# A change to a kernel

A Trainium2 kernel in raw Bass. Each change is traced through the code before it is run; then its result is given, and at the end why.

## The inputs

From the reference program:

~~~python
D_MODEL = 1024
BATCH = 1
SEQ = 256
DEPTH = 1
N_HEADS = 8
QK_NOPE_DIM = 64
QK_ROPE_DIM = 32
V_HEAD_DIM = 64
Q_LORA_RANK = 256
KV_LORA_RANK = 256
ROPE_THETA = 10000.0
ATTN_WIDTH = N_HEADS * V_HEAD_DIM
Q_BLOCK = 128
FOURIER_GROUPS = 8
FOURIER_GROUP_DIM = 64
FOURIER_WIDTH = FOURIER_GROUPS * FOURIER_GROUP_DIM
N_BRANCHES = 2
N_EXPERT_GROUPS = 4
EXPERTS_PER_GROUP = 8
N_EXPERTS = N_EXPERT_GROUPS * EXPERTS_PER_GROUP
TOP_K_INNER = 2
D_EXPERT = 256
N_ADA = 6
EPS = 1e-6
IN_SIZES = (Q_LORA_RANK, KV_LORA_RANK, QK_ROPE_DIM, FOURIER_WIDTH, N_BRANCHES * D_MODEL)
IN_SPLITS = tuple(int(v) for v in np.cumsum(IN_SIZES)[:-1])
IN_COLS = int(sum(IN_SIZES))
DEPTH_2 = 2
GRID_W = 64
CTX_LEN = 256
HEAD_DIM = 64
NA_HEADS = D_MODEL // 2 // HEAD_DIM
NA_WIN_ROWS = 8
NA_WIN_COLS = 16
DIFF_HEAD_DIM = 64
DIFF_V_DIM = 2 * DIFF_HEAD_DIM
DIFF_HEADS = D_MODEL // 2 // DIFF_V_DIM
NA_WIDTH = NA_HEADS * HEAD_DIM
DIFF_QK_WIDTH = DIFF_HEADS * 2 * DIFF_HEAD_DIM
N_MOD = 9
def setup_inputs(seed=0):
    out = dict(first_inputs(seed))
    for name, value in second_inputs(seed + 1).items():
        if name != "x":
            out[name + "_2"] = value
    return out
def setup_inputs(seed=0):
    import zlib
    import numpy as np
    out = dict(_drawn_inputs(seed))
    spreads = {}
    factors = {'g_norm_mix': 8.0,
     'g_q_lat': 8.0,
     'g_kv_lat': 8.0,
     'b_gates': 8.0,
     'g_norm_ffn': 2.821,
     'b_router_group': 6.133,
     'b_router_expert': 8.0,
     'na_rpb_2': 6.134}
    for name, (base, spread) in spreads.items():
        noise = np.random.default_rng([zlib.crc32(name.encode()), seed]).standard_normal(out[name].shape)
        drawn = base * np.exp(spread * noise) if base else spread * noise
        out[name] = __import__('jax').numpy.asarray(drawn.astype(out[name].dtype))
    for name, factor in factors.items():
        out[name] = (out[name] * factor).astype(out[name].dtype)
    return out
~~~

## The kernel

This version passes the check below. Parts that the changes do not touch are left out, as marked.

~~~python
import concourse.bass as bass
from concourse import mybir
from contextlib import ExitStack
import numpy as np
P = 128
D = 1024
KD = D // P
S = 256
TB = S // P
EPS = 1e-6
H1, NOPE, ROPE, VD = 8, 64, 32, 64
QKD = NOPE + ROPE
# ... lines 13 to 16 left out
FU = 256
D_FF = 2816
FF_UNITS = D_FF // FU
# ... lines 20 to 24 left out
PAGE = 2048
SLOTS = 3
# ... lines 27 to 38 left out
for _name, _c in (("win_q", 1), ("win_kv", 1), ("win_f", 2), ("win_g", 8), ("uq", 1), ("uk", 1),
                  ("uv", 1), ("br", 4), ("wout", 4), ("moe", NEXP * UNIT_PAGES), ("ctx_ff", FF_UNITS * UNIT_PAGES),
# ... lines 41 to 53 left out
for _name, _c in (("first", 8), ("gates", 13), ("moe", 25), ("ctx_ff", FF_UNITS), ("ff00", FF_UNITS),
# ... lines 55 to 61 left out
for _a, _b in ((0, 8), (2, 9)):
    MOD_SWAP[MOD_AT["ctx_ff"] + _a], MOD_SWAP[MOD_AT["ctx_ff"] + _b] = MOD_AT["ctx_ff"] + _b, MOD_AT["ctx_ff"] + _a
# ... lines 64 to 69 left out
assert len(MOD_UNITS) == MOD_AT["ctx_ff"] - MOD_AT["moe"]
assert MOD_AT["ctx_ff"] + 6 == (MOD0 + 40) // 2 and 2 * MOD_AT["ff11"] >= MOD1 + 64
def build(nc, pages, mpages, acts, vecs, mbias, small):
# ... lines 73 to 75 left out
    with ctx:
# ... lines 77 to 79 left out
        def sem(name):
            if name not in sems:
                sems[name] = ctx.enter_context(nc.semaphore(name))
            return sems[name]
        raw = sb("raw", [P, SLOTS, PAGE])
        W6 = sb("W6", [P, 2 * SLOTS, PAGE], f32r)
        WH, WL = W6[:, 0:SLOTS, :], W6[:, SLOTS:2 * SLOTS, :]
        mraw = sb("mraw", [P, MSLOTS, PAGE])
        MACC = sb("MACC", [P, 2, 2, FU])
        HT = sb("HT", [P, KD, S])
        CT = sb("CT", [P, KD, S])
        YH = sb("YH", [P, KD, S], f32r)
        YL = sb("YL", [P, KD, S], f32r)
        YC2 = sb("YC2", [P, 2, KD, S], f32r)
        YCH, YCL = YC2[:, 0], YC2[:, 1]
# ... lines 95 to 124 left out
        ST = sb("ST", [P, 32])
# ... lines 126 to 128 left out
        def reg(off, *dims, parts=P):
            n = int(np.prod(dims))
            v = R[0:parts, off:off + n]
# ... lines 132 to 172 left out
        def expert_raw(u, part):
            return XRf if (u, part) == (1, 1) else raw[:, LANDED[u, part] % SLOTS, :]
        def expert_in(u, part):
# ... lines 176 to 178 left out
            return sem(f"expert_page_in_{n % SLOTS}"), 16 * (n // SLOTS + 1)
# ... lines 180 to 193 left out
        def down_page(u):
            return reg(6144, PAGE) if u % 2 == 0 else XRf if u < 4 * NE8 else reg(4096, PAGE)
# ... lines 196 to 211 left out
        FIRST = {0: first_view(mraw[:, 0, :]), 2: first_view(mraw[:, 1, :]), 4: reg(6400, KD, FU), 6: reg(8448, KD, FU),
                 1: reg(0, KD, FU), 3: reg(2048, KD, FU), 5: CT[:], 7: first_view(raw[:, SLOTS - 1, :])}
        ROWS = [reg(5376 + FU * j, FU, parts=1) for j in range(4)]
# ... lines 215 to 218 left out
        slot = [sem(f"page_in_{i}") for i in range(SLOTS)]
        mslot = [sem(f"mod_page_in_{i}") for i in range(MSLOTS)]
        s_hi = sem("page_hi")
        s_lo = sem("page_lo")
# ... lines 223 to 248 left out
        def tile(name, n, banks, reader, page=None, own=None, free=None):
            for i in range(n):
                ends = page(i) if callable(page) else None if page is None else page + i
                if own is not None:
                    ready = own
                elif ends is None:
                    done[0] += 1
                    ready = (s_tile, done[0])
                else:
                    ready = (s_page, ends + 1)
                if free is not None:
# ... lines 260 to 264 left out
                tiles[name, i] = (b, ready, rel)
                order.append((name, i))
        PA = {name: at - (MOE_PAGES if at > PAGE_AT["moe"] else 0) for name, at in PAGE_AT.items()}
# ... lines 268 to 277 left out
        tile("kv", 1, (1,), "dve", PA["win_kv"])
# ... lines 279 to 306 left out
        for half in range(2):
            for kind in range(2):
                for q in (2 * half, 2 * half + 1):
                    tile(f"br{'af'[kind]}{q}", 1, ((2, 3), (4, 5))[kind][q % 2:q % 2 + 1], "dve",
                         page=BR_AT + 2 * half + kind if q % 2 else None)
# ... lines 312 to 319 left out
        sums("acc_ctx", PA["ctx_ff"] + FF_UNITS * UNIT_PAGES - 1)
# ... lines 321 to 383 left out
        def opened(pe, name, i=0):
            if prev_free[name, i] is not None:
                pe.wait_ge(*prev_free[name, i])
            return bank(name, i)
# ... lines 388 to 407 left out
        FIRST_OF = {"moe": 1, "ctx_ff": 2, "ff00": 4, "ff01": 7, "ff10": 8, "ff11": 10}
# ... lines 409 to 411 left out
        MID_NORM = {"ctx_ff": ((1, "ss3"), (3, "ss4")), "ff00": ((2, "ss5"),), "ff01": (), "ff10": (), "ff11": ()}
        ONE, BOTH = (1,), (1, 2)
        PASSES, _u = {}, 0
        for name, n, src, acc, parts in (
                ("ctx_ff", FF_UNITS, "yc", "acc_ctx", ((1, (ONE, BOTH)), (1, (BOTH, ONE)), (1, (ONE, BOTH)), (1, (BOTH, ONE)),
# ... lines 417 to 441 left out
        def _(sp):
            def page(p, i=0):
                if p >= SLOTS:
                    sp.wait_ge(s_lo, i * 2 * UNIT_PAGES + (p + 1 - SLOTS))
                src = MIX_ORDER[p] if p in MIX_ORDER and isinstance(i, int) else \
                    MID_ORDER[p] if p in MID_ORDER and isinstance(i, int) else \
                    i * 2 * UNIT_PAGES + p + (MOE_PAGES if p >= PA["ctx_ff"] else 0)
                sp.dma_start(raw[:, p % SLOTS, :], pages[src]).then_inc(slot[p % SLOTS], 16)
# ... lines 450 to 459 left out
            for p in range(1, PA["moe"]):
                if p == SLOTS - 1:
# ... lines 462 to 468 left out
                if p == SLOTS - 1:
# ... lines 470 to 479 left out
            def group_page(j):
                return nc.values_load(GI[0:1, GSLOTS - 1 - j:GSLOTS - j], engines=[mybir.EngineType.SP], min_val=PAGE_AT["moe"],
                                      max_val=PAGE_AT["moe"] + (NG - 1) * NE8 * UNIT_PAGES,
                                      skip_runtime_bounds_check_because="the group's number is held to the last one on the chip")
# ... lines 484 to 486 left out
            sp.wait_ge(s_lo, PA["ctx_ff"])
            for u in range(NUNIT + 1):
                if u < NUNIT:
                    for part in range(2):
                        if (u, part) != (1, 1) and LANDED[u, part] >= SLOTS:
                            sp.wait_ge(*low_done(*LAND[LANDED[u, part] - SLOTS]))
# ... lines 493 to 504 left out
            for name in ("ctx_ff", "ff00", "mixer", "ff01", "ff10", "cin", "ff11"):
# ... lines 506 to 523 left out
                    units(sp, PASSES[name][5], unit)
        @block.gpsimd
        def _(pool):
            def rest(p, i=0):
                pool.wait_ge(s_hi, i * SLOTS + (p + 1))
                nc.gpsimd.tensor_tensor(WL[:, p % SLOTS, :], raw[:, p % SLOTS, :], WH[:, p % SLOTS, :].bitcast(f32),
                                        ALU.subtract).then_inc(s_lo, 1)
            chain = [0]
            def link(ins):
                chain[0] += 1
                ins.then_inc(sem("pool_chain"), 1)
                pool.wait_ge(sem("pool_chain"), chain[0])
            p_ = nc.gpsimd
            pool.wait_ge(sem("in_pos"), 32)
            link(p_.tensor_copy(AK[:, 0, :], POSI))
            link(p_.tensor_scalar(ANG[:, 0, :], AK[:, 0, :], INVF[:, 0:1], None, ALU.mult))
            link(p_.tensor_copy(ANG[:, 1, :], ANG[:, 0, :]))
            MAGIC = 1.5 * 2.0 ** 23
            link(p_.tensor_scalar(AK[:, 0, :], ANG[:, 0, :], 1.0 / (2.0 * np.pi), 0.25, ALU.mult, ALU.add))
            link(p_.tensor_scalar(AK[:, 1, :], ANG[:, 1, :], 1.0 / (2.0 * np.pi), None, ALU.mult))
            link(p_.tensor_scalar(AK, AK, MAGIC, None, ALU.add))
            link(p_.tensor_scalar(AK, AK, MAGIC, None, ALU.subtract))
            two_pi = 2.0 * np.pi
            parts = []
            left = two_pi
            for scale in (2.0 ** 5, 2.0 ** 13, 2.0 ** 21):
                part = np.round(left * scale) / scale
                parts.append(float(part))
                left -= part
            parts.append(float(np.float32(left)))
            for part in parts:
                link(p_.tensor_scalar(CSA, AK, -part, None, ALU.mult))
                link(p_.tensor_tensor(ANG, ANG, CSA, ALU.add))
            link(p_.tensor_scalar(ANG[:, 0, :], ANG[:, 0, :], float(np.pi / 2), None, ALU.add))
            PI = float(np.nextafter(np.float32(np.pi), np.float32(0)))
            p_.tensor_scalar(ANG, ANG, PI, -PI, ALU.min, ALU.max).then_inc(sem("ang"), 1)
            def ring(p0, n):
                with pool.Fori(0, n // SLOTS) as i:
                    for q in range(SLOTS):
# ... lines 563 to 569 stand in the diff
            for u in range(2, NUNIT):
                for part in range(2):
                    if (u, part) not in BY_POOL:
                        continue
                    pool.wait_ge(s_mhi, 2 * u + part + 1)
                    if u < NUNIT - 1:
                        p_.tensor_tensor(PAIRL[u % 2][:, part].rearrange("p k n -> p (k n)"), expert_raw(u, part),
                                         PAIRH[u % 2][:, part, :].bitcast(f32), ALU.subtract).then_inc(s_mlo, 1)
                        continue
                    for h, low in enumerate(low_parts(u, part)):
                        half = slice(h * PAGE // 2, (h + 1) * PAGE // 2)
                        last = p_.tensor_tensor(low.rearrange("p k n -> p (k n)"), expert_raw(u, part)[:, half],
                                                PAIRH[u % 2][:, part, half].bitcast(f32), ALU.subtract)
                    last.then_inc(s_mlo, 1)
            pool.wait_ge(s_gu, NUNIT)
            ring(PA["ctx_ff"], RPAGES - PA["ctx_ff"])
        @block.tensor
        def _(pe):
            mm = nc.tensor.matmul
            def mm3(out, w, x, start, stop):
                mm(out, w[0], x[0], start=start, stop=False, skip_group_check=True)
                mm(out, w[0], x[1], start=False, stop=False, skip_group_check=True)
                return mm(out, w[1], x[0], start=False, stop=stop, skip_group_check=True)
            def mm3x(out, x, w, start, stop):
                mm(out, x[0], w[0], start=start, stop=False, skip_group_check=True)
                mm(out, x[1], w[0], start=False, stop=False, skip_group_check=True)
                return mm(out, x[0], w[1], start=False, stop=stop, skip_group_check=True)
            def arrived(p, i=0):
                pe.wait_ge(s_lo, i * 2 * UNIT_PAGES + (p + 1))
                return WH[:, p % SLOTS, :], WL[:, p % SLOTS, :]
            def shaped(pair, pattern, **sizes):
                return [x.rearrange(pattern, **sizes) for x in pair]
            def mod_product(m, i=0, nv=1):
                pe.wait_ge(s_macc, i * 2 + (m + 1))
                if m:
                    pe.wait_ge(s_modev, i * 2 + m)
                for b in range(2):
                    for vi in range(nv):
                        last = mm(PS[MODB][:, S + 2 * b + vi:S + 2 * b + vi + 1], MACC[:, m % 2, vi, b * P:(b + 1) * P],
                                  ONES[:, 0:1], start=True, stop=True, skip_group_check=True)
                last.then_inc(s_modp, 1)
            def norm_chunk(n, c):
                ps = opened(pe, f"ss{n}") if c == 0 else bank(f"ss{n}")
                pe.wait_ge(s_sq, NCH * n + c + 1)
                for k in (2 * c, 2 * c + 1):
                    last = mm(ps[:, 0:S], ONES[:], XR[:, k, :], start=(k == 0), stop=(k == KD - 1), skip_group_check=True)
                if c == NCH - 1:
                    last.then_inc(s_tile, 1)
            def norm(n):
                for c in range(NCH):
                    norm_chunk(n, c)
            def y_ready(n, k=KD - 1):
                pe.wait_ge(s_y, KD * SPLITS[n] + k + 1)
            def first_page(n, ps, x, w):
                return tile_page(ps, x, w, lambda k: pe.wait_ge(s_yf, KD * n + k + 1), lambda k: y_ready(n, k))
            def tile_page(ps, x, w, high, low):
                for k in range(KD):
                    high(k)
                    for h in range(2):
                        o = ps[:, h * S:(h + 1) * S]
                        mm(o, w(0, k, h), x[0][:, k, :], start=(k == 0 and h == 0), stop=False, skip_group_check=True)
                        mm(o, w(1, k, h), x[0][:, k, :], start=False, stop=False, skip_group_check=True)
                    low(k)
                    for h in range(2):
# ... lines 634 to 646 stand in the diff
                    last.then_inc(s_page, 1)
                return last
            Y, YC = (YH, YL), (YCH, YCL)
            def ff_pass(name, norm_of, between=()):
                p0, u0, n, src, acc, parts = PASSES[name]
                x = OPERANDS[src]
                tail = TAIL[name] if name in TAIL else None
                before(acc)
                for b in GU:
                    rel = last_read[b]
                    if rel is not None:
                        pe.wait_ge(*rel)
                def unit(u, i, vectors):
                    p, U = p0 + UNIT_PAGES * u, u0 + u
                    for j in range(2):
                        w = shaped(arrived(p + j, i), "p (k g n) -> p k g n", k=KD, g=2)
                        pe.wait_ge(s_hid, i * 4 + (2 * U + j + 1))
                        if u == 0 and j == 0:
                            first_page(norm_of, PS[GU[j]], x, lambda a, k, g: w[a][:, k, g, :]).then_inc(s_page, 1)
                            if name == "ctx_ff":
                                last_scatter()
                            continue
                        for g in range(2):
                            for k in range(KD):
                                last = mm3(PS[GU[j]][:, g * S:(g + 1) * S], [a[:, k, g, :] for a in w],
                                           [a[:, k, :] for a in x], k == 0, k == KD - 1)
                        last.then_inc(s_page, 1)
                    if vectors:
                        for at_unit, ss in MID_NORM[name]:
                            if u >= at_unit:
                                pe.wait_ge(*tiles[ss, 0][2])
                        mod_product(MOD_AT[name] + u - 1, i, len(vectors[1]))
                    w = shaped(arrived(p + 2, i), "p (j n) -> p j n", j=2)
                    def down(b, j):
                        if u == 0 and j == 0 and b % 2 == 0:
                            opened(pe, acc, b // 2)
                        return mm3(PS[ACC[b // 2]][:, (b % 2) * S:(b % 2 + 1) * S],
                                   [a[:, j, b * P:(b + 1) * P] for a in w], (HH[:, j, :], HL[:, j, :]),
                                   u == 0 and j == 0 and b % 2 == 0, True)
# ... lines 686 to 692 left out
                    if u == n - 1 and tail is not None:
# ... lines 694 to 697 left out
                last_read.clear()
                for b in range(8):
                    last_read[b] = None
                for key in order:
                    if key[0] == name:
                        break
                    last_read[tiles[key][0]] = tiles[key][2]
            pe.wait_ge(sem("ones"), 1)
            def row_sum(j):
                pe.wait_ge(sem(f"first_in_{BY_PE[j]}"), 16)
                for k in range(KD):
                    last = mm(PS[1 + j][0:1, 0:FU], CA[:, k, 0:1], FIRST[BY_PE[j]][:, k, :], start=(k == 0), stop=(k == KD - 1))
                last.then_inc(sem("row_summed"), 1)
            def row_turn(j):
                pe.wait_ge(sem("row_copied") if j < 3 else sem("last_row_copied"), j + 1 if j < 3 else 1)
                for b in range(2):
                    c = S + 2 * BY_PE[j] + b
                    last = mm(PS[MODB][:, c:c + 1], ROWS[j][:, b * P:(b + 1) * P], ONES[0:1, 0:1], start=True, stop=True,
                              skip_group_check=True)
                return last
            def column_sum(j):
                pe.wait_ge(sem("first_summed"), j + 1)
                for b in range(2):
                    c = S + 2 * BY_DVE[j] + b
                    mm(PS[MODB][:, c:c + 1], MACC[:, j // 2, j % 2, b * P:(b + 1) * P], ONES[:, 0:1], start=True, stop=True,
                       skip_group_check=True)
            pe.wait_ge(sem("silu_c"), 1)
            row_sum(0)
            row_sum(1)
            norm(0)
            row_sum(2)
            column_sum(0)
            column_sum(1)
            row_turn(0)
            row_turn(1)
            row_sum(3)
            column_sum(2)
            row_turn(2)
            column_sum(3)
# ... lines 737 to 743 stand in the diff
            ps = opened(pe, "kr")
            for k in range(KD):
                last = mm(ps[NOPE:QKD, 0:S], WKR[:, k, :], XS[:, k, :], start=(k == 0), stop=(k == KD - 1))
            last.then_inc(s_tile, 1)
            ps = opened(pe, "sslat")
            pe.wait_ge(sem("lat_sq"), 2)
            for t in range(2):
                for k in range(KL):
                    last = mm(ps[:, t * S:(t + 1) * S], ONES[:], XR[:, t * KL + k, :], start=(k == 0), stop=(k == KL - 1))
            last.then_inc(s_tile, 1)
            mod_product(9)
            linear(PA["win_f"], opened(pe, "f", 0), Y)
            linear(PA["win_f"] + 1, opened(pe, "f", 1), Y)
            ps = opened(pe, "rotk")
            pe.wait_ge(sem("kr_sin"), 1)
            mm(ps[NOPE:QKD, 0:S], ROTA[NOPE:QKD, NOPE:QKD], KS[NOPE:QKD, :], start=True, stop=True).then_inc(s_tile, 1)
            def gate(q):
                linear(G_AT[q], opened(pe, f"g{q}"), Y)
            def up_query(t):
                w = shaped([a[:, 0:KL * H1 * QKD] for a in arrived(UP_AT["uq"])], "p (k h n) -> p k h n", k=KL, h=H1)
                ps = opened(pe, f"qh{t}")
                for hh in range(2):
                    for k in range(KL):
                        last = mm3(ps[0:QKD, hh * S:(hh + 1) * S], [a[:, k, 2 * t + hh, :] for a in w],
                                   [a[:, k, :] for a in YC], k == 0, k == KL - 1)
                last.then_inc(s_tile if t < 3 else s_page, 1)
            def up_key(t):
                w = shaped([a[:, 0:KL * H1 * NOPE] for a in arrived(UP_AT["uk"])], "p (k h n) -> p k h n", k=KL, h=H1 // 2)
                ps = opened(pe, f"kh{t}")
                for hh in range(2):
                    for k in range(KL):
                        last = mm3(ps[:, hh * S:(hh + 1) * S], [a[:, k, 2 * t + hh, :] for a in w],
                                   [a[:, KL + k, :] for a in YC], k == 0, k == KL - 1)
                last.then_inc(s_tile if t < 1 else s_page, 1)
            def turn_query(t):
                ps = opened(pe, f"rot{t}")
                pe.wait_ge(sem("q_sin"), t + 1)
                mm(ps[NOPE:QKD, :], ROTA[NOPE:QKD, NOPE:QKD], QS[NOPE:QKD, 2 * t:2 * t + 2, :].rearrange("p a t -> p (a t)"),
# ... lines 782 to 793 left out
            w = shaped([a[:, 0:KL * H1 * VD] for a in arrived(UP_AT["uv"])], "p (k n) -> p k n", k=KL)
# ... lines 795 to 863 left out
            for half in range(2):
                for kind, x in ((0, [a[:, 0:4, :] for a in YC]), (1, [a[:, 4:8, :] for a in YC])):
                    if half == 0:
                        pe.wait_ge(*((sem("at_done"), 4), (sem("fo_done"), 2))[kind])
                    for q in (2 * half, 2 * half + 1):
                        ps = opened(pe, f"br{'af'[kind]}{q}")
                        last = linear(BR_AT + 2 * half + kind, ps, x, k_tiles=4, wcol=512, off=(q % 2) * S, inc=(q % 2 == 1))
                        if q % 2 == 0:
                            last.then_inc(s_tile, 1)
                if half == 0:
                    mod_product(18)
            for q in range(4):
                ps = opened(pe, "wout", q)
                if q == 0:
                    w = shaped(arrived(PA["wout"]), "p (k n) -> p k n", k=KD)
                    tile_page(ps, Y, lambda a, k, h: w[a][:, k, h * P:(h + 1) * P],
                              lambda k: pe.wait_ge(sem("merged"), k // 2 + 1), lambda k: None).then_inc(s_page, 1)
                else:
                    linear(PA["wout"] + q, ps, Y)
# ... lines 883 to 1065 left out
            ff_pass("ctx_ff", 2, (lambda: mid_norm("ctx_ff", 1, 3), lambda: None, lambda: mid_norm("ctx_ff", 3, 4)))
            ff_pass("ff00", 4, (lambda: None, lambda: mid_norm("ff00", 2, 5)))
            mod_product(MOD_AT["mixer"] - 1)
            linear(PA["proj_a"], opened(pe, "kac0"), YC, inc=False, ready=lambda k: y_ready(5, k)).then_inc(s_tile, 1)
            norm(6)
            linear(PA["proj_a"] + 1, opened(pe, "kac1"), YC, inc=False).then_inc(s_tile, 1)
            for q in range(2):
                linear(PA["proj_a"] + q, opened(pe, "kax", q), Y, ready=(lambda k: y_ready(6, k)) if q == 0 else None)
            def value(p, ps, x, inc):
                w = shaped(arrived(p), "p (k n) -> p k n", k=KD)
# ... lines 1076 to 1079 left out
                if inc is not None:
                    last.then_inc(inc, 1)
            value(VA_AT[0], opened(pe, "va0", 0), Y, None)
            value(VA_AT[0], opened(pe, "va0", 1), YC, s_page)
            mod_product(MOD_AT["mixer"])
            for q in range(2):
                linear(QA_AT[q], opened(pe, "qa", q), Y)
            mod_product(MOD_AT["mixer"] + 1)
            value(VA_AT[1], opened(pe, "va1x"), Y, s_tile)
# ... lines 1089 to 1129 left out
            def key2(i, c):
                last = linear(PA["proj_b"] + 2 + i, opened(pe, f"kb{'xc'[c]}{i}"), (Y, YC)[c], inc=(c == 1))
# ... lines 1132 to 1134 left out
            for q in range(2):
                linear(PA["proj_b"] + q, opened(pe, f"qb{q}"), Y)
# ... lines 1137 to 1145 left out
            value(PA["proj_b"] + 4, opened(pe, "vb0", 0), Y, None)
            value(PA["proj_b"] + 4, opened(pe, "vb0", 1), YC, s_page)
            value(PA["proj_b"] + 5, opened(pe, "vb1x"), Y, s_tile)
# ... lines 1149 to 1189 left out
            def out_half(q, half):
                w = shaped(arrived(PA["aout"] + q), "p (k n) -> p k n", k=KD)
                ps = opened(pe, "aout", q) if half == 0 else bank("aout", q)
                for b in range(2):
                    for k in range(4 * half, 4 * half + 4):
                        if half and q == 0 and b == 0:
                            pe.wait_ge(sem("sub_norm"), (k - 4) // 2 + 1)
                        last = mm3(ps[:, b * S:(b + 1) * S], [a[:, k, b * P:(b + 1) * P] for a in w],
                                   [a[:, k, :] for a in Y], k == 0 and b == 0, k == KD - 1)
                if half:
# ... lines 1200 to 1216 left out
            for q in range(4):
                ps = opened(pe, f"cg{q}")
                if q == 0:
                    w = shaped(arrived(PA["cin"]), "p (k n) -> p k n", k=KD)
                    first_page(9, ps, Y, lambda a, k, h: w[a][:, k, h * P:(h + 1) * P]).then_inc(s_page, 1)
                else:
                    linear(PA["cin"] + 2 * q, ps, Y)
                linear(PA["cin"] + 2 * q + 1, opened(pe, f"ch{q}"), Y)
                mod_product(MOD_AT["cin"] - 1 + q)
            for q in range(4):
                linear(PA["cin"] + 8 + q, opened(pe, "cb", q), Y)
                if 1 <= q < 3:
                    mod_product(MOD_AT["cin"] + 2 + q)
            for q in range(4):
                ps = opened(pe, "cout", q)
                if q == 0:
                    w = shaped(arrived(PA["cout"]), "p (k n) -> p k n", k=KD)
                    tile_page(ps, YC, lambda a, k, h: w[a][:, k, h * P:(h + 1) * P],
                              lambda k: pe.wait_ge(sem("bv_done"), k // 2 + 1), lambda k: None).then_inc(s_page, 1)
                else:
                    linear(PA["cout"] + q, ps, YC)
# ... lines 1238 to 1242 left out
        def _(act):
# ... lines 1244 to 1249 left out
            def free(ins, name, i=0):
                assert tiles[name, i][2][0] is s_fa or tiles[name, i][2][0] == s_fa
# ... lines 1252 to 1255 left out
            def norm_squares(n, source=None, page=None):
# ... lines 1257 to 1260 left out
                for c in range(NCH):
                    if source is not None:
                        act.wait_ge(s_fd, tiles[source, c][2][1])
                    f(XR[:, 2 * c:2 * c + 2, :], src[:, 2 * c:2 * c + 2, :], ACT.Square).then_inc(s_sq, 1)
                    if page is not None and c < NCH - 1:
# ... lines 1266 to 1272 left out
            def norm_scaled(n, ks=range(KD)):
                src, dst, _, _, sc, sh, vi = NORMS[n]
                if sh is None:
# ... lines 1276 to 1282 left out
            def split(p, i=0):
                if p >= SLOTS:
                    act.wait_ge(s_page, i * 2 * UNIT_PAGES + (p + 1 - SLOTS))
                act.wait_ge(slot[p % SLOTS], i * (2 * UNIT_PAGES // SLOTS * 16) + 16 * (p // SLOTS + 1))
                f(WH[:, p % SLOTS, :], raw[:, p % SLOTS, :], ACT.Copy).then_inc(s_hi, 1)
            at, cap = [0], [PA["ctx_ff"] - 1]
            def after(p):
                while at[0] <= min(p + SLOTS, cap[0]):
                    split(at[0])
                    at[0] += 1
            def ff_pass(name, between=()):
                p0, u0, n, src, acc, parts = PASSES[name]
                assert at[0] == p0 + SLOTS
                def unit(u, i, vectors):
                    p = p0 + UNIT_PAGES * u
                    for j in range(2):
                        act.wait_ge(s_page, i * 2 * UNIT_PAGES + (p + j + 1))
                        f(SIL[:, j, :], PS[GU[j]][:, 0:S], ACT.Silu).then_inc(s_silu, 1)
                        if p + j + SLOTS < RPAGES:
                            split(p + j + SLOTS, i)
                    if p + 2 + SLOTS < RPAGES and not (u == n - 1 and name in TAIL):
                        split(p + 2 + SLOTS, i)
                units(act, parts, unit, between)
                at[0] = p0 + UNIT_PAGES * n + SLOTS - (1 if name in TAIL else 0)
# ... lines 1307 to 1322 left out
            def row_copy(j):
                act.wait_ge(sem("row_summed"), j + 1)
                f(ROWS[j], PS[1 + j][0:1, 0:FU], ACT.Copy).then_inc(sem("row_copied"), 1)
# ... lines 1326 to 1328 left out
            after(PA["win_q"] - SLOTS)
            row_copy(2)
            after(PA["win_q"] + 1 - SLOTS)
# ... lines 1332 to 1339 left out
            ps = filled(act, "kv")
# ... lines 1341 to 1343 left out
            after(PA["win_kv"])
# ... lines 1345 to 1358 left out
            def exp1(h):
                act.wait_ge(sem("mx1"), h + 1)
                ps = bank(f"s{h}")
                for qb in range(TB):
                    c = 4 * (h % 2) + qb
                    last = soft_exp(PROB1[h % 3][:, qb, :], ps[:, qb * S:(qb + 1) * S], ST[:, c:c + 1], ST[:, c + 2:c + 3])
# ... lines 1365 to 1407 left out
            act.wait_ge(s_page, PA["ctx_ff"])
            gathered_hi(0, 0)
            def split_halves(part):
                act.wait_ge(*expert_in(0, part))
                for half in range(2):
                    cols = slice(half * PAGE // 2, (half + 1) * PAGE // 2)
                    f(PAIRH[0][:, part, cols], expert_raw(0, part)[:, cols], ACT.Copy)\
                        .then_inc(s_mhi if half else sem("expert_first_half_high"), 1)
# ... lines 1416 to 1450 left out
            after(PA["ctx_ff"] - SLOTS)
            hid_copy(NUNIT - 1)
            after(PA["ctx_ff"] - 1)
            out_copy(GSLOTS - 1)
            norm_squares(3, "acc_moe")
            ff_pass("ctx_ff", (state_norm, lambda: None, lambda: norm_result(4)))
# ... lines 1457 to 1478 left out
            f(ST[:, 24:25], EPSC[:, 0:1], ACT.Exp)
            for a in range(NA_N + 2):
                if a < NA_N:
                    act.wait_ge(sem("mx2"), a + 1)
                    c = 4 * (a % 2)
                    soft_exp(PROBA[:, a % 4, :], bank(f"sa{a}")[:, :], ST[:, c:c + 1], ST[:, c + 2:c + 3])\
# ... lines 1485 to 1503 left out
            def sub_root(t):
                f(ST[:, 16 + 4 * t:20 + 4 * t], filled(act, "sssub", t)[:, 0:4], ACT.Sqrt, bias=EPSC[:, 0:1], scale=1.0 / P)\
                    .then_inc(sem("sub_root"), 1)
            after(PA["proj_b"] + 4)
            for a in range(DF_N + 2):
                if a < DF_N:
                    for mp in range(2):
                        act.wait_ge(sem("mx3"), 2 * a + mp + 1)
                        c = 4 * (a % 2) + mp
                        soft_exp(PROBD[a % 3][:, mp, :], bank(f"sd{2 * a + mp}")[:, :], ST[:, c:c + 1], ST[:, c + 2:c + 3])\
# ... lines 1514 to 1549 left out
        def _(dve):
# ... lines 1551 to 1563 left out
            def mod_sum(m, vectors, i=0):
# ... lines 1565 to 1568 left out
                for k in range(KD):
                    if k:
                        dve.wait_ge(s_mx, i * 2 * (KD - 1) + ((KD - 1) * m + k))
                    for slot_v, vi in enumerate(vectors):
                        part, c = PS[MISC][:, slot_v * FU:(slot_v + 1) * FU], CA[:, k, vi:vi + 1]
# ... lines 1574 to 1580 left out
            def mod_take(m, i=0, nv=1):
                dve.wait_ge(s_modp, i * 2 + (m + 1))
                cols = (lambda x: x[:, bass.ds(i * 4 + 2 * m, 2), 0:nv]) if not isinstance(i, int) else \
                    (lambda x: x[:, 2 * mod_at(m):2 * mod_at(m) + 2, 0:nv])
                v.tensor_tensor(cols(MODT), PS[MODB][:, S:S + 4].rearrange("p (b v) -> p b v", v=2)[:, :, 0:nv], cols(MB),
# ... lines 1586 to 1596 left out
            def norm_low(n, q):
# ... lines 1598 to 1600 left out
                v.scalar_tensor_tensor(out=lo[:, q, :], in0=XR[:, q, :], scalar=MODT[:, sh + q, vi:vi + 1],
                                       in1=hi[:, q, :].bitcast(f32), op0=ALU.add, op1=ALU.subtract).then_inc(s_y, 1)
            def norm_head(n):
# ... lines 1604 to 1606 left out
                if sc is None:
# ... lines 1608 to 1623 left out
            def split(x, pair, k):
                link(v.tensor_copy(pair[0][:, k, :], x))
                return v.tensor_tensor(pair[1][:, k, :], x, pair[0][:, k, :].bitcast(f32), ALU.subtract)
# ... lines 1627 to 1640 left out
            def ff_pass(name, between=()):
# ... lines 1642 to 1644 left out
                def unit(u, i, vectors):
                    U = u0 + u
                    for j in range(2):
# ... lines 1648 to 1656 left out
                        v.tensor_tensor(HL[:, j, :], hid, HH[:, j, :].bitcast(f32), ALU.subtract).then_inc(s_hid, 1)
                    if vectors:
                        mod_take(MOD_AT[name] + u - 1, i, len(vectors[1]))
                        if MOD_AT[name] + u < NMODP and not (u == n - 1 and name in TAIL):
                            mod_sum(MOD_AT[name] + u, vectors[0], i)
                units(dve, parts, unit, between)
                hx[0] += steps * 2 * n
            hx = [0]
            v.memset(EPSC[:], EPS).then_inc(sem("eps"), 1)
            v.memset(SIL[:, 0, :], 0.0).then_inc(s_hid, 1)
            v.memset(SIL[:, 1, :], 0.0).then_inc(s_hid, 1)
            v.memset(MACC[:], 0.0)
            v.memset(ONES[:], 1.0).then_inc(sem("ones"), 1)
            dve.wait_ge(sem("ones"), 1)
            dve.wait_ge(sem("in_vecs"), 16)
            dve.wait_ge(sem("silu_c"), 1)
            for j, m in enumerate(BY_DVE):
                dve.wait_ge(sem(f"first_in_{m}"), 16)
                if j:
                    dve.wait_ge(sem("first_summed"), j)
                part = PS[MISC][:, 0:FU]
                for k in range(KD):
                    if k:
                        dve.wait_ge(s_mx, 2 * ((KD - 1) * j + k))
                    out = MACC[:, j // 2, j % 2, :] if k == KD - 1 else part
                    if k == 0:
                        last = v.tensor_scalar(out, FIRST[m][:, k, :], CA[:, k, 0:1], None, ALU.mult)
                    else:
                        last = v.scalar_tensor_tensor(out=out, in0=FIRST[m][:, k, :], scalar=CA[:, k, 0:1], in1=part,
                                                      op0=ALU.mult, op1=ALU.add)
                    if k < KD - 1:
                        last.then_inc(s_mx, 2)
                last.then_inc(sem("first_summed"), 1)
                if j == 2:
                    norm_coef(0)
            dve.wait_ge(sem("first_summed"), len(BY_DVE))
            v.memset(ST[:, 26:27], 0.0).then_inc(s_macc, len(FIRST))
            dve.wait_ge(sem("row_summed"), 4)
            v.tensor_copy(ROWS[3], PS[4][0:1, 0:FU]).then_inc(sem("last_row_copied"), 1)
            dve.wait_ge(sem("in_mb"), 16)
            dve.wait_ge(s_modp, len(FIRST))
# ... lines 1698 to 1703 stand in the diff
            ps = filled(dve, "kr")[NOPE:QKD, 0:S]
            v.tensor_tensor(QK[NOPE:QKD, 8, :], ps, CSA[NOPE:QKD, 0, :], ALU.mult).then_inc(sem("kr_cos"), 1)
            free(v.tensor_tensor(KS[NOPE:QKD, :], ps, CSA[NOPE:QKD, 1, :], ALU.mult), "kr")
            dve.wait_ge(*tiles["kr", 0][2])
            v.memset(ST[:, 28:29], 0.0).then_inc(sem("kr_sin"), 1)
            dve.wait_ge(*tiles["sslat", 0][2])
            link(v.reciprocal(RT[:], RT[:]))
            for half in range(2):
                name = ("q", "kv")[half]
                ps = filled(dve, name)
                for t in range(2):
                    g = vec(("g_q", "g_kv")[half], t)
                    o = ps[:, t * S:(t + 1) * S]
                    last = v.scalar_tensor_tensor(out=o, in0=o, scalar=g, in1=RT[:, half * S:(half + 1) * S],
                                                  op0=ALU.mult, op1=ALU.mult)
                link(last)
                k = slice(2 * half, 2 * half + 2)
                split(two(ps), OPERANDS["yc"], k).then_inc(sem("lat_n"), 1)
                dve.wait_ge(sem("lat_n"), half + 1)
                free(v.memset(ST[:, 27:28], 0.0), name)
            for q in range(2):
                free(v.tensor_copy(FT[:, 2 * q:2 * q + 2, :], two(filled(dve, "f", q))), "f", q)
            dve.wait_ge(sem("kr_cos"), 1)
            ps = filled(dve, "rotk")[NOPE:QKD, 0:S]
            free(v.tensor_tensor(KH[NOPE:QKD, :, :], ps.unsqueeze(1).broadcast_to([ROPE, H1, S]),
                                 QK[NOPE:QKD, 8:9, :].broadcast_to([ROPE, H1, S]), ALU.add), "rotk")
            def sines(t):
                ps = filled(dve, f"qh{t}")
                scale = float(QKD) ** -0.5
                k = slice(2 * t, 2 * t + 2)
                v.scalar_tensor_tensor(out=QS[NOPE:QKD, k, :], in0=two(ps)[NOPE:QKD], scalar=scale,
                                       in1=CSA[NOPE:QKD, 1:2, :].broadcast_to([ROPE, 2, S]), op0=ALU.mult, op1=ALU.mult)\
                    .then_inc(sem("q_sin"), 1)
                free(v.scalar_tensor_tensor(out=QK[:, k, :], in0=two(ps)[0:QKD], scalar=scale,
                                            in1=CSA[:, 0:1, :].broadcast_to([QKD, 2, S]), op0=ALU.mult, op1=ALU.mult), f"qh{t}")
            def turned(t):
                ps, k = filled(dve, f"rot{t}"), slice(2 * t, 2 * t + 2)
                dve.wait_ge(*tiles[f"qh{t}", 0][2])
                ins = v.tensor_tensor(QK[NOPE:QKD, k, :], two(ps)[NOPE:QKD], QK[NOPE:QKD, k, :], ALU.add)
# ... lines 1743 to 1763 left out
            v.memset(ST[:, 31:32], 0.0).then_inc(sem("rope1"), 1)
            mod_step(10, (0,))
            mod_step(11, (0,))
            def max1(h):
                ps = filled(dve, f"s{h}")
                c = 4 * (h % 2)
                v.tensor_reduce(ST[:, c:c + 2], two(ps), AX.X, ALU.max, negate=True).then_inc(sem("mx1"), 1)
            def norm1(h):
                c = 4 * (h % 2)
                dve.wait_ge(sem("exp1"), h + 1)
                link(v.reciprocal(ST[:, c + 2:c + 4], ST[:, c + 2:c + 4]))
                v.tensor_tensor(PROB1[h % 3], PROB1[h % 3],
                                ST[:, c + 2:c + 4].unsqueeze(2).broadcast_to([P, TB, S]), ALU.mult)\
# ... lines 1777 to 1799 left out
            v.memset(ST[:, 31:32], 0.0).then_inc(sem("at_done"), 4)
            mod_step(12, (0,))
            for t in range(2):
                free(split(two(filled(dve, "fs", t)), OPERANDS["yc"], slice(4 + 2 * t, 6 + 2 * t)), "fs", t)
            dve.wait_ge(*tiles["fs", 1][2])
            v.memset(ST[:, 30:31], 0.0).then_inc(sem("fo_done"), 2)
            link(v.tensor_scalar(LAMT[:, 5:6], vec("subln", 0), 1.0 - LAM_INIT, None, ALU.mult))
            dve.wait_ge(sem("lam_exp"), 1)
            link(v.tensor_tensor(LAMT[:, 4:5], LAMT[:, 2:3], LAMT[:, 3:4], ALU.subtract))
# ... lines 1809 to 1814 left out
            for half in range(2):
                for q in (2 * half, 2 * half + 1):
                    ps, k = filled(dve, f"bra{q}"), slice(2 * q, 2 * q + 2)
                    free(v.tensor_tensor(G[:, k, :], two(ps), G[:, k, :], ALU.mult), f"bra{q}")
                for q in (2 * half, 2 * half + 1):
                    ps, k = filled(dve, f"brf{q}"), slice(2 * q, 2 * q + 2)
# ... lines 1821 to 1823 left out
                    v.tensor_tensor(lo[:, k, :], two(ps), hi[:, k, :].bitcast(f32), ALU.subtract).then_inc(sem("merged"), 1)
                    dve.wait_ge(sem("merged"), q + 1)
                    free(v.memset(ST[:, 29:30], 0.0), f"brf{q}")
                if half == 0:
# ... lines 1828 to 1835 left out
            def rw(i, *dims, off=0):
                n = int(np.prod(dims))
                a = RW[:, i, off:off + n]
# ... lines 1839 to 1859 left out
            link(v.tensor_tensor(ge, LG[:, :, 0:NG], over(gm, NG), ALU.subtract))
# ... lines 1861 to 1870 left out
            d1, oh1, oh2 = rw(2, TB, NE8, off=16), rw(3, TB, NE8, off=16), rw(3, TB, NE8, off=32)
# ... lines 1872 to 1889 left out
            link(v.tensor_tensor(begin, end, many, ALU.subtract))
# ... lines 1891 to 1915 left out
            v.tensor_tensor(RW[:, 1, 8:10], m2, m1, ALU.subtract).then_inc(sem("rt_d2"), 1)
# ... lines 1917 to 1928 left out
            def gathered_lo(j, r):
                dve.wait_ge(s_xh, 2 * j + r + 1)
                ps = PS[3] if j == 0 and r == 1 else PS[5]
                k = slice(4 * r, 4 * r + 4)
                v.tensor_tensor(XGL[j % 2][:, k, :], ps[:, :].rearrange("p (k n) -> p k n", k=4),
                                XGH[j % 2][:, k, :].bitcast(f32), ALU.subtract).then_inc(s_xl, 1)
# ... lines 1935 to 1946 left out
            def out_low(j):
                if j:
                    dve.wait_ge(s_sct, 4 * j)
                for n in range(2):
                    half = slice(n * 512, (n + 1) * 512)
                    dve.wait_ge(s_os, 2 * j + n + 1)
                    v.tensor_tensor(OSL[:, half], PS[n][:, :], OSH[:, half].bitcast(f32), ALU.subtract).then_inc(s_osl, 1)
            gathered_lo(0, 0)
            def low_halves(part):
                for half in range(2):
                    cols, ks = slice(half * PAGE // 2, (half + 1) * PAGE // 2), slice(half * KD // 2, (half + 1) * KD // 2)
                    if half == 0:
# ... lines 1959 to 1961 left out
                    v.tensor_tensor(PAIRL[0][:, part, ks].rearrange("p k n -> p (k n)"), expert_raw(0, part)[:, cols],
                                    PAIRH[0][:, part, cols].bitcast(f32), ALU.subtract)\
                        .then_inc(sem("expert_early_low") if half else sem("expert_first_half_low"), 1)
            def expert_low(u, part):
                dve.wait_ge(s_mhi, 2 * u + part + 1)
                v.tensor_tensor(PAIRL[u % 2][:, part].rearrange("p k n -> p (k n)"), expert_raw(u, part),
                                PAIRH[u % 2][:, part, :].bitcast(f32), ALU.subtract).then_inc(low_done(u, part)[0], 1)
# ... lines 1969 to 2016 left out
            ff_pass("ctx_ff", (lambda: norm(3), lambda: None, lambda: norm(4)))
# ... lines 2018 to 2034 left out
            def maxa(a):
# ... lines 2036 to 2041 left out
                v.tensor_reduce(ST[:, c:c + 1], ps[:, :], AX.X, ALU.max, negate=True).then_inc(sem("mx2"), 1)
            def norma(a):
                c = 4 * (a % 2)
                dve.wait_ge(sem("exp2"), a + 1)
                link(v.reciprocal(ST[:, c + 2:c + 3], ST[:, c + 2:c + 3]))
                v.tensor_scalar(PROBA[:, a % 4, :], PROBA[:, a % 4, :], ST[:, c + 2:c + 3], None, ALU.mult)\
# ... lines 2048 to 2081 left out
            v.memset(ST[:, 31:32], 0.0).then_inc(sem("rope2"), 1)
# ... lines 2083 to 2087 left out
            def maxd(a):
                for mp in range(2):
                    ps = filled(dve, f"sd{2 * a + mp}")
                    c = 4 * (a % 2) + mp
                    v.tensor_reduce(ST[:, c:c + 1], ps[:, :], AX.X, ALU.max, negate=True).then_inc(sem("mx3"), 1)
            def normd(a):
                c = 4 * (a % 2)
                dve.wait_ge(sem("exp3"), 2 * a + 2)
                link(v.reciprocal(ST[:, c + 2:c + 4], ST[:, c + 2:c + 4]))
                prob = PROBD[a % 3]
                link(v.tensor_scalar(prob[:, 1, :], prob[:, 1, :], ST[:, c + 3:c + 4], LAMT[:, 4:5], ALU.mult, ALU.mult))
                v.scalar_tensor_tensor(out=prob[:, 0, :], in0=prob[:, 0, :], scalar=ST[:, c + 2:c + 3],
                                       in1=prob[:, 1, :], op0=ALU.mult, op1=ALU.subtract)\
                    .then_inc(sem("pn3"), 1)
            for a in range(DF_N + 4):
# ... lines 2103 to 2106 left out
                if a == 1:
                    split(XR[:, 0:4, :], OPERANDS["y"], slice(0, 4)).then_inc(sem("na_split"), 1)
# ... lines 2109 to 2112 left out
            for t in range(2):
                k, root = slice(2 * t, 2 * t + 2), ST[:, 16 + 4 * t:20 + 4 * t]
# ... lines 2115 to 2124 left out
                split(MG[:, k, :], OPERANDS["y"], slice(4 + 2 * t, 6 + 2 * t)).then_inc(sem("sub_norm"), 1)
# ... lines 2126 to 2156 left out
            for q in range(4):
                ps = filled(dve, "cb", q)
                k = slice(2 * q, 2 * q + 2)
# ... lines 2160 to 2162 left out
                v.tensor_tensor(lo[:, k, :], two(ps), hi[:, k, :].bitcast(f32), ALU.subtract).then_inc(sem("bv_done"), 1)
                dve.wait_ge(sem("bv_done"), q + 1)
                free(v.memset(ST[:, 29:30], 0.0), "cb", q)
# ... lines 2166 to 2172 left out
def _page_k(w):
    k, n = w.shape
    return w.reshape(k // P, P, n // FU, FU).transpose(2, 1, 0, 3).reshape(n // FU, P, PAGE)
def _ff_pages(g, u, d):
    n = g.shape[1] // FU
    gu = np.stack([g.reshape(KD, P, n, 2, P), u.reshape(KD, P, n, 2, P)], axis=4)
    gu = gu.transpose(2, 3, 1, 0, 4, 5).reshape(n, 2, P, PAGE)
    dn = d.reshape(n, 2, P, D).transpose(0, 2, 1, 3).reshape(n, 1, P, PAGE)
# ... lines 2181 to 2183 left out
def kernel(**inputs):
# ... lines 2185 to 2187 left out
    pg = np.zeros((NPAGES, P, PAGE), np.float32)
    def put(name, x, at=0, width=PAGE):
# ... lines 2190 to 2195 left out
    put("win_kv", _page_k(w_in[:, 256:512]))
# ... lines 2197 to 2201 left out
    for i, key in enumerate(("w_branch_attn", "w_branch_fourier")):
        w = a[key][0].reshape(4, P, 2, 512).transpose(2, 1, 0, 3).reshape(2, P, PAGE)
        put("br", w, at=2 * i)
    put("wout", _page_k(a["w_out"][0]))
    def ff(name, units):
        put(name, units.reshape(-1, P, PAGE))
# ... lines 2208 to 2212 left out
    ff("ctx_ff", ffw[0][0])
# ... lines 2214 to 2222 left out
    put("cin", np.concatenate([np.stack([cg, hh], 1).reshape(8, P, PAGE), bg]))
# ... lines 2224 to 2287 left out
~~~

## The check

Each version is built for the chip and then run in the instruction-level simulator with its race detector on. The run must end, and the outputs must be finite and agree with the reference within bounds. A version can fail by a data race, a semaphore race, a deadlock, NaN or inf, wrong values, a read of memory that it has not written, or a refusal by the build. The simulator fills memory that was never written with NaN and refuses most reads of bytes that still belong to an earlier tile.

## Change 1, to the kernel above

~~~diff
--- before.py
+++ after.py
@@ -563,7 +563,11 @@
                         rest(p0 + q, i)
                 for p in range(p0 + n // SLOTS * SLOTS, p0 + n):
                     rest(p)
-            ring(0, PA["ctx_ff"])
+            rest(0)
+            pool.wait_ge(sem("second_page_half_low"), 2)
+            p_.memset(ST[:, 25:26], 0.0).then_inc(s_lo, 1)
+            rest(2)
+            ring(SLOTS, PA["ctx_ff"] - SLOTS)
             p_.iota(IOTA, [[1, P]], base=0, channel_multiplier=0, allow_small_or_imprecise_dtypes=True)
             p_.iota(PIDX, [[0, 1]], base=0, channel_multiplier=1, allow_small_or_imprecise_dtypes=True)\
                 .then_inc(sem("iota"), 1)
@@ -634,13 +638,19 @@
                         last = mm(ps[:, h * S:(h + 1) * S], w(0, k, h), x[1][:, k, :], start=False, stop=(k == KD - 1),
                                   skip_group_check=True)
                 return last
-            def linear(p, ps, x, ready=None, k_tiles=KD, wcol=FU, off=0, inc=True):
-                w = shaped([a[:, 0:k_tiles * wcol] for a in arrived(p)], "p (k n) -> p k n", k=k_tiles)
+            def linear(p, ps, x, ready=None, k_tiles=KD, wcol=FU, off=0, inc=True, first_half=None):
+                if first_half is None:
+                    arrived(p)
+                else:
+                    pe.wait_ge(*first_half)
+                w = shaped([a[:, p % SLOTS, 0:k_tiles * wcol] for a in (WH, WL)], "p (k n) -> p k n", k=k_tiles)
                 for b in range(2):
                     c = off + b * P
                     for k in range(k_tiles):
                         if ready is not None and b == 0:
                             ready(k)
+                        if first_half is not None and b == 0 and k == k_tiles // 2:
+                            pe.wait_ge(first_half[0], first_half[1] + 1)
                         last = mm3(ps[:, b * S:(b + 1) * S], [a[:, k, c:c + P] for a in w], [a[:, k, :] for a in x],
                                    k == 0, k == k_tiles - 1)
                 if inc:
@@ -737,7 +747,7 @@
             row_turn(3).then_inc(s_modp, len(FIRST))
             w = shaped(arrived(PA["win_q"]), "p (k n) -> p k n", k=KD)
             first_page(0, opened(pe, "q"), Y, lambda a, k, h: w[a][:, k, h * P:(h + 1) * P]).then_inc(s_page, 1)
-            linear(PA["win_kv"], opened(pe, "kv"), Y)
+            linear(PA["win_kv"], opened(pe, "kv"), Y, first_half=(sem("second_page_half_low"), 1))
             mod_product(8)
             pe.wait_ge(sem("in_small"), 16 * N_SMALL)
             pe.wait_ge(s_xs, KD)
@@ -1698,6 +1708,11 @@
             v.tensor_tensor(MODT[:, 0:16, 0], PS[MODB][:, S:S + 16], MB[:, 0:16, 0], ALU.add).then_inc(s_modev, len(FIRST))
             dve.wait_ge(s_modev, MOD_AT["gates"])
             norm(0)
+            dve.wait_ge(s_hi, 2)
+            for half in range(2):
+                cols = slice(half * PAGE // 2, (half + 1) * PAGE // 2)
+                v.tensor_tensor(WL[:, 1, cols], raw[:, 1, cols], WH[:, 1, cols].bitcast(f32), ALU.subtract)\
+                    .then_inc(sem("second_page_half_low"), 1)
             mod_sum(8, (0,))
             mod_step(9, (0,))
             dve.wait_ge(sem("csa"), 1)
~~~

### Trace

1. The diff in order.
   - Pool: `ring(0, PA["ctx_ff"])` becomes `rest(0)`, a wait on `second_page_half_low` >= 2, a memset of `ST[:, 25:26]` that increments `s_lo`, `rest(2)`, and `ring(SLOTS, PA["ctx_ff"] - SLOTS)`.
   - PE: `linear` takes `first_half`. It replaces the `arrived(p)` wait and adds a wait at `b == 0`, `k == k_tiles // 2`. The operand slices now come from `WH`, `WL` directly.
   - PE: the `win_kv` call passes `(sem("second_page_half_low"), 1)`.
   - DVE: after `norm(0)`, a wait `s_hi` >= 2, then two subtractions into `WL[:, 1, cols]`, each incrementing `second_page_half_low`.

2. Page numbers. The list before `moe` is 1+1+2+8+1+1+1+4+4 = 23, so `PA["ctx_ff"]` = 23, with `win_q` = 0 and `win_kv` = 1. Page 1 lies in slot 1 % 3 = 1, which is the slot DVE writes.

3. Pool counts. Formerly there were 7 trips of 3 pages plus a tail of 2. Now pages 0, 1, 2 are three separate increments, and `ring(3, 20)` makes 6 trips.
   - Trip 0 handles pages 3, 4, 5 and waits `s_hi` >= 4, 5, 6. Trip 3 waits 9+4 = 13, 14, 15 for pages 12, 13, 14. Trip 5 waits 19, 20, 21 for pages 18, 19, 20.
   - The tail is `range(3 + 18, 23)`, pages 21 and 22, waiting 22 and 23.
   - The total on `s_lo` is 3 + 18 + 2 = 23, so the later `sp.wait_ge(s_lo, PA["ctx_ff"])` and the second ring keep their base. The slots of `rest(p0 + q)` are 0, 1, 2 as required, since `p0` = 3.

4. Does `s_lo` = 2 still mean that page 1 is finished? Its second increment is the Pool memset, issued after Pool waited for both DVE halves. All `s_lo` increments remain on Pool in the order page 0, page 1, page 2. The Trainium skill warns that Pool cores need not be in step between instructions, but says an instruction completes only when all eight are done. The memset shares no bytes with `rest(0)` or `rest(2)`, so that warning has no data path here.

5. Can `raw[:, 1]` be overwritten while DVE reads it? SP's `page(4)` waits `s_lo` >= 4+1-3 = 2, hence the memset, hence both DVE subtractions. For `WH[:, 1]`, ACT's `split(4)` waits `s_page` >= 2. That is the completion of the `win_kv` product, whose PE stream waited for `second_page_half_low` >= 2. Both overwrites are ordered.

6. Can Pool's `rest(4)` collide with DVE's or PE's use of `WL[:, 1]`? It waits `s_hi` >= 5, which follows ACT's `split(4)` and so `s_page` >= 2. PE has finished reading by then.

7. Does DVE read finished data? It waits `s_hi` >= 2. ACT's `split(0)` and `split(1)` are the first two increments, and each waits for its DMA with `slot[p % SLOTS]` >= 16. The high part in `WH[:, 1, cols]` and the landed page are covered. The wait names the full 16, as the Trainium skill requires for a landed DMA.

8. Do the halves match the k tiles? `cols` is 0:1024, then 1024:2048. `linear` views 2048 columns as k = 8 by n = 256, so the first half is k = 0..3 and the second k = 4..7. The first wait is >= 1. At `b == 0`, k = 4 the wait is >= 2, before the `mm3` for that k. For `b` = 1 all of the page is present. PE reads `WH[:, 1]` without its own `s_hi` wait, but the DVE increments follow DVE's `s_hi` wait, so the order is transitive.

9. Can the wait >= 1 be met by the wrong increment? Both increments are on DVE. The Trainium skill describes VectorE as a strict FIFO queue, so the first half supplies value 1 and the second value 2. No other printed line increments this name.

10. Other calls of `linear`. With `first_half=None`, `arrived(p)` still waits `s_lo` >= p + 1. The slice `a[:, p % SLOTS, 0:k_tiles * wcol]` is what slicing its return value gave. The `br` calls use 4 * 512 = 2048 columns as before. `Y` is ready for `win_kv` because `first_page(0, ...)` already waited through `y_ready(0, 7)`.

11. Can the new wait form a cycle? Pool waits for DVE after `norm(0)`; DVE waits for ACT's `split(1)`.
   - ACT reaches it at `after(PA["win_q"] + 1 - SLOTS)`, that is `min(-2 + 3, 22)` = 1. The preceding `row_copy(2)` needs `row_summed` >= 3.
   - PE gives that in `row_sum(2)`, after `norm(0)`'s sums, with no need of `s_lo`. Page 1 has p < SLOTS, so neither its load nor its split waits on `s_lo` or `s_page`.
   - PE's first `s_lo` wait is for page 0, supplied by `rest(0)` before Pool blocks.
   - DVE's `mod_sum(8)` and `mod_step(9)` come after the subtractions, so `mod_product(8)` behind `win_kv` is not needed first.

12. Could SP, now held at `page(4)` until `norm(0)` ends, hold a load that `norm(0)` needs? `first_in_*`, `in_mb` and `in_vecs` are waited before it; their issue lines are left out. Page 5 already needed `s_lo` >= 3, and page 2 goes into `raw[:, SLOTS - 1]`, where `FIRST[7]` sits, so first pages must be issued ahead of that. No printed load for `norm(0)` stands behind page 4.

13. `ST[:, 25:26]`: printed writers use columns 0–7, 16–24 and 26–31; none uses 25, and nothing printed reads it. Some `ST` lines are left out. A small SBUF memset is legal on Pool.

14. Operands on DVE: inputs and output are SBUF, full partitions, and both inputs start in quadrant 0, so the Trainium skill's two-quadrant hang does not apply. The f32r output with a `bitcast(f32)` input is the same arithmetic as Pool's `rest`. `raw`, `WL` and `WH` are names of `build`, visible in each block. The values are unchanged.

15. Weighing. The riskiest access is SP's reload of `raw[:, 1]` beside DVE's reads, closed by `pool.wait_ge(sem("second_page_half_low"), 2)` before the increment that `page(4)` needs. The remaining doubt is in unseen lines: another use of `ST` column 25, or SP's issue order. The printed lines forecast a pass.

Verdict before the run: it passes the check (chance of passing: 88 in 100).

### Result

The version passed the check.

## Why change 1 passed

A near version failed with a semaphore race:

~~~text
SemaphoreRace: DVE (I-15251) increments semaphore 106:page_lo from 1 to 2 and is not ordered after PE (I-2077)'s wait for it >= 1, which can be met by Pool (I-1811) (incremented it to 1) and also by this update: on hardware the wait may pass after either.
~~~

From that version to this one:

~~~diff
--- before.py
+++ after.py
@@ -565,5 +565,6 @@
                     rest(p)
             rest(0)
-            pool.wait_ge(s_lo, 2)
+            pool.wait_ge(sem("second_page_half_low"), 2)
+            p_.memset(ST[:, 25:26], 0.0).then_inc(s_lo, 1)
             rest(2)
             ring(SLOTS, PA["ctx_ff"] - SLOTS)
@@ -650,5 +651,5 @@
                             ready(k)
                         if first_half is not None and b == 0 and k == k_tiles // 2:
-                            arrived(p)
+                            pe.wait_ge(first_half[0], first_half[1] + 1)
                         last = mm3(ps[:, b * S:(b + 1) * S], [a[:, k, c:c + P] for a in w], [a[:, k, :] for a in x],
                                    k == 0, k == k_tiles - 1)
@@ -1712,5 +1713,5 @@
                 cols = slice(half * PAGE // 2, (half + 1) * PAGE // 2)
                 v.tensor_tensor(WL[:, 1, cols], raw[:, 1, cols], WH[:, 1, cols].bitcast(f32), ALU.subtract)\
-                    .then_inc(s_lo if half else sem("second_page_half_low"), 1)
+                    .then_inc(sem("second_page_half_low"), 1)
             mod_sum(8, (0,))
             mod_step(9, (0,))
~~~

The easiest place to break is the count on `s_lo`. Page 1's low part is now written by DVE, while `arrived` reads `s_lo` as "pages 0 to p are done".

The near version had DVE's second half raise that count: `.then_inc(s_lo if half else sem("second_page_half_low"), 1)`. The only wait added on DVE before it is `s_hi` >= 2, and no printed line orders it after Pool's `rest(0)`. A wait for 1 could therefore be met by Pool's page 0 or by DVE's page 1. The message reports that it is not ordered after the wait either: the increment "is not ordered after PE (I-2077)'s wait for it >= 1", which Pool (I-1811) can also meet. The PE wait is likely page 0's, in `arrived(PA["win_q"])`; the message does not name the source line.

Here the two DVE subtractions increment only `second_page_half_low`. Pool waits for 2 there and raises `s_lo` itself, with `p_.memset(ST[:, 25:26], 0.0).then_inc(s_lo, 1)` between `rest(0)` and `rest(2)`. Every printed `s_lo` increment thus comes from one engine in page order, as in the kernel before the change, where Pool's `rest` made them all. PE's second-half wait moved to DVE's semaphore as well, whose two increments come from DVE alone.

On a chip. No chip run of this version is shown, and a pass in the simulator leaves that open.

The trace in hindsight. Step 4 decided it: "All `s_lo` increments remain on Pool in the order page 0, page 1, page 2". Step 9 did the same for the new semaphore, whose two increments come from DVE in queue order. Recounted: 23 pages, 3 + 18 + 2 increments, tail pages 21 and 22 waiting 22 and 23, page 4 needing `s_lo` >= 2. Step 12 on SP's issue order and step 13 on column 25 rested in part on left-out lines; the pass settles both for the simulator.

To carry over. When part of a counted sequence moves to another engine, check that the shared count is still raised by one engine in order, or that each foreign increment is ordered after the waits it could wrongly meet or after the increments that those waits count.
